# Transformer layer: stick-breaking and windowed attention, then product-key expert retrieval

A Trainium2 kernel in raw Bass, and a series of changes to it. Each change is traced through the code, then its result is given.

The kernel works on 1024 rows of 1024 features in 8 tiles of 128 rows, phase by phase, and each phase takes its working buffers in its own ExitStack and runs its engines in an `nc.Block()`. `project` normalises x and makes queries, keys and values, `stick` and `window` compute the two kinds of attention, `mix` adds the residual, and `key_scores` stores the scores against the product keys. In `experts` VectorE picks 128 rows per token, GpSimd gathers rows of `peer_u` and `peer_v` into rings of 8, VectorE forms the dot products, ScalarE scales the identity into diagonals, and TensorE accumulates the weighted rows in PSUM. `finish` adds the residual, normalises, and leaves the tile in `y` for the sync program to store. Within a phase, order between engines comes from semaphores, raised on completion or with `sem_inc`, and awaited with `wait_ge`.

## The inputs

The reference program's inputs, by name, type and shape:

~~~text
x: float32 [1, 1024, 1024]
norm1_g: float32 [1, 1024]
w_in: float32 [1, 1024, 2304]
sb_out_g: float32 [1, 512]
swa_out_g: float32 [1, 512]
swa_sinks: float32 [1, 8]
w_out: float32 [1, 1024, 1024]
norm2_g: float32 [1, 1024]
peer_w_q: float32 [1, 1024, 2048]
peer_keys1: float32 [1, 8, 128, 128]
peer_keys2: float32 [1, 8, 128, 128]
peer_u: float32 [1, 16384, 1024]
peer_v: float32 [1, 16384, 1024]
final_g: float32 [1024]
~~~

## The kernel

This version passes the check below. Parts that the changes do not touch are left out, as marked.

~~~python
from contextlib import ExitStack
import concourse.bass as bass
from concourse import mybir
F32 = mybir.dt.float32
I32 = mybir.dt.int32
U32 = mybir.dt.uint32
ALU = mybir.AluOpType
ACT = mybir.ActivationFunctionType
AX = mybir.AxisListType.X
P = 128
SEQ = 1024
D = 1024
TILES = SEQ // P
CH = D // P
HALF = 512
DH = 64
HEADS = 8
D_SB = HEADS * DH
KV = 2
GRP = HEADS // KV
D_IN = 3 * D_SB + HEADS * DH + 2 * KV * DH
COLS = 256
PH = 8
NK = 128
TOPK = 16
PICKS = PH * TOPK
SIDES = 2 * PH
EPS = 1e-6
LOW = -1.0e30
LOWEST = -3.0e38
GELU_C = 0.7978845608028654
GELU_A = 0.044715
def place(h):
    return (h % 2) * (HEADS // 2) + h // 2
def place4(g):
    return (g % 2) * (GRP // 2) + g // 2
def bcast(ap, shape):
    return ap.to_broadcast(shape)
def constants(nc, ctx, sem):
    def sb(name, shape, dt=F32):
        return ctx.enter_context(nc.sbuf_tensor(name, shape, dt))
# ... lines 42 to 46 left out
    dist_i = sb("dist_i", [P, 2 * P], I32)
    dist = sb("dist", [P, 2 * P])
    blank = sem("blank")
    made = sem("made")
# ... lines 51 to 53 left out
    with nc.Block() as block:
        @block.gpsimd
        def _(pool):
            nc.gpsimd.memset(ident[:], 0.0).then_inc(blank, 1)
            nc.gpsimd.memset(tri[:], 1.0).then_inc(blank, 1)
            nc.gpsimd.memset(ones[:], 1.0).then_inc(blank, 1)
            nc.gpsimd.memset(minus_half[:], -0.5).then_inc(blank, 1)
            nc.gpsimd.iota(dist_i[:], pattern=[[-1, 2 * P]], base=P, channel_multiplier=1).then_inc(dist_ready, 1)
            pool.wait_ge(blank, 4)
            nc.gpsimd.affine_select(out=ident[:], in_=ident[:], compare_op=ALU.not_equal, fill=1.0, base=0,
                                    pattern=[[-1, P]], channel_multiplier=1).then_inc(made, 1)
            nc.gpsimd.affine_select(out=tri[:], in_=tri[:], compare_op=ALU.is_ge, fill=0.0, base=0,
                                    pattern=[[-1, P]], channel_multiplier=1).then_inc(made, 1)
            pool.wait_ge(slope_done, HEADS)
            nc.gpsimd.affine_select(out=bias[:], in_=bias[:], compare_op=ALU.is_ge, fill=LOW, base=P,
                                    pattern=[[0, HEADS], [-1, 2 * P]], channel_multiplier=1).then_inc(cut, 1)
            pool.wait_ge(cut, 1)
            nc.gpsimd.affine_select(out=bias[:], in_=bias[:], compare_op=ALU.is_ge, fill=LOW, base=-1,
                                    pattern=[[0, HEADS], [1, 2 * P]], channel_multiplier=-1).then_inc(cut, 1)
        @block.vector
        def _(dve):
            dve.wait_ge(dist_ready, 1)
            nc.vector.tensor_copy(dist[:], dist_i[:]).then_inc(dist_ready, 1)
            dve.wait_ge(dist_ready, 2)
            for h in range(HEADS):
                at = h // GRP * GRP + place4(h % GRP)
                nc.vector.tensor_scalar(bias[:, at, :], dist[:], -(2.0 ** -(8.0 * (h + 1) / HEADS)), None,
                                        ALU.mult).then_inc(slope_done, 1)
    return ident, tri, ones, bias, minus_half
def project(nc, sem, x, norm1_g, w_in, ident, minus_half, qk_t, sb_v, wq_t, wk_t, sw_v):
    groups = D_IN // COLS
    ring = 4
    XR = 4
    w_view = w_in.rearrange("(c p) n -> p c n", p=P)
    with ExitStack() as ctx:
        xs = ctx.enter_context(nc.sbuf_tensor("pj_x", [P, XR, D], F32))
        xn = ctx.enter_context(nc.sbuf_tensor("pj_xn", [P, 2, D], F32))
        h_t = ctx.enter_context(nc.sbuf_tensor("pj_ht", [P, CH, SEQ], F32))
        w = ctx.enter_context(nc.sbuf_tensor("pj_w", [P, ring, CH, COLS], F32))
        g_t = ctx.enter_context(nc.sbuf_tensor("pj_g", [P, CH], F32))
        ss = ctx.enter_context(nc.sbuf_tensor("pj_ss", [P, TILES], F32))
        ms = ctx.enter_context(nc.sbuf_tensor("pj_ms", [P, TILES], F32))
        rstd = ctx.enter_context(nc.sbuf_tensor("pj_rstd", [P, TILES], F32))
        tp = ctx.enter_context(nc.psum_tensor("pj_tp", [P, 2, CH, P], F32))
        acc = ctx.enter_context(nc.psum_tensor("pj_acc", [P, 4, HALF], F32))
# ... lines 99 to 128 left out
        with nc.Block() as block:
            @block.sync
            def _(sp):
                with nc.allow_non_contiguous_dma(reason="one gain per feature, 4 KB in all"):
                    sp.dma_start(g_t[:], norm1_g.rearrange("(c p) -> p c", p=P)).then_inc(g_in, 16)
                for t in range(TILES):
                    if t >= XR:
                        sp.wait_ge(normed, t - XR + 1)
                    sp.dma_start(xs[:, t % XR, :], x[t * P:(t + 1) * P, :]).then_inc(x_in[t], 16)
                for g in range(groups):
                    if g >= ring:
                        sp.wait_ge(acc_full, ends[g - ring])
                    sp.dma_start(w[:, g % ring, :, :], w_view[:, :, g * COLS:(g + 1) * COLS]).then_inc(
                        w_loaded[g % ring], 16)
            @block.scalar
            def _(act):
                for t in range(TILES):
                    act.wait_ge(x_in[t], 16)
                    if t >= 2:
                        act.wait_ge(turned, t - 1)
                    nc.scalar.activation(xn[:, t % 2, :], xs[:, t % XR, :], ACT.Square,
                                         accum_out=ss[:, t:t + 1]).then_inc(squared, 1)
                for n, (_, _, _, _, dest, scale) in enumerate(units):
                    act.wait_ge(acc_full, n + 1)
                    width = dest.shape[-1]
                    nc.scalar.activation(dest, acc[:, n % 4, 0:width], ACT.Copy, scale=scale).then_inc(acc_read, 1)
            @block.gpsimd
            def _(pool):
                for t in range(TILES):
                    pool.wait_ge(mean_done, t + 1)
                    nc.gpsimd.tensor_tensor(rstd[:, t:t + 1], ms[:, t:t + 1], minus_half[:, 0:1], ALU.pow).then_inc(rstd_done, 1)
            @block.vector
            def _(dve):
                def evacuate(t):
                    dve.wait_ge(turned, t + 1)
                    nc.vector.tensor_tensor(h_t[:, :, t * P:(t + 1) * P], tp[:, t % 2, :, :],
                                            bcast(g_t[:, :].unsqueeze(2), [P, CH, P]), ALU.mult).then_inc(ht_ready, 1)
                dve.wait_ge(g_in, 16)
                for t in range(TILES):
                    dve.wait_ge(squared, t + 1)
                    nc.vector.tensor_scalar(ms[:, t:t + 1], ss[:, t:t + 1], 1.0 / D, EPS, ALU.mult,
                                            ALU.add).then_inc(mean_done, 1)
                    dve.wait_ge(rstd_done, t + 1)
                    nc.vector.tensor_scalar(xn[:, t % 2, :], xs[:, t % XR, :], rstd[:, t:t + 1], None,
                                            ALU.mult).then_inc(normed, 1)
                    if t >= 1:
                        evacuate(t - 1)
                evacuate(TILES - 1)
# ... lines 177 to 205 left out
def stick(nc, sem, tri, ones, qk_t, sb_v, mixed):
    steps = [(i, kb) for i in range(TILES) for kb in range(i, -1, -1)]
    W = HEADS * P
    with ExitStack() as ctx:
        lsp = ctx.enter_context(nc.sbuf_tensor("st_l", [P, 2, W], F32))
        zs = ctx.enter_context(nc.sbuf_tensor("st_zs", [P, 3, W], F32))
        soft = ctx.enter_context(nc.sbuf_tensor("st_sp", [P, 3, W], F32))
        later = ctx.enter_context(nc.sbuf_tensor("st_s", [P, 2, W], F32))
        a = ctx.enter_context(nc.sbuf_tensor("st_a", [P, 2, W], F32))
        z = ctx.enter_context(nc.psum_tensor("st_z", [P, 2, W], F32))
        csum = ctx.enter_context(nc.psum_tensor("st_c", [P, W], F32))
        o = ctx.enter_context(nc.psum_tensor("st_o", [P, 2, D_SB], F32))
# ... lines 218 to 231 left out
        def is_sum(n):
            return steps[n][1] < steps[n][0] - 1
        sums = [sum(is_sum(m) for m in range(n + 1)) for n in range(len(steps))]
        def carry_of(n):
            return later[:, n % 2, :] if is_sum(n) else soft[:, (n - 1) % 3, :]
        with nc.Block() as block:
# ... lines 238 to 287 left out
            def _(act):
                def copy(n):
                    act.wait_ge(z_ready, n + 1)
                    if n >= 3:
                        act.wait_ge(diff_done, n - 2)
                    nc.scalar.activation(zs[:, n % 3, :], z[:, n % 2, :], ACT.Copy).then_inc(z_copied, 1)
                def log_terms(n):
                    act.wait_ge(abs_done, n + 1)
                    nc.scalar.activation(lsp[:, n % 2, :], lsp[:, n % 2, :], ACT.Exp, scale=-1.0).then_inc(exp_done, 1)
                    act.wait_ge(exp_done, n + 1)
                    nc.scalar.activation(lsp[:, n % 2, :], lsp[:, n % 2, :], ACT.Ln, bias=1.0).then_inc(log_done, 1)
                def weights(n):
                    i, kb = steps[n]
                    act.wait_ge(diff_done, n + 1)
                    if kb == i:
                        act.wait_ge(diff_cut, i + 1)
                    nc.scalar.activation(a[:, n % 2, :], a[:, n % 2, :], ACT.Exp).then_inc(a_ready, 1)
                copy(0)
                copy(1)
                log_terms(0)
                for n in range(len(steps)):
                    if n + 2 < len(steps):
                        copy(n + 2)
                    if n + 1 < len(steps):
                        log_terms(n + 1)
                    weights(n)
# ... lines 314 to 351 left out
            @block.gpsimd
            def _(pool):
                for n, (i, kb) in enumerate(steps):
                    if kb == i:
                        pool.wait_ge(soft_done, n + 1)
                        cut = soft[:, n % 3, :].rearrange("p (h q) -> p h q", h=HEADS)
                        nc.gpsimd.affine_select(out=cut, in_=cut, compare_op=ALU.is_gt, fill=0.0, base=0,
                                                pattern=[[0, HEADS], [1, P]], channel_multiplier=-1).then_inc(soft_cut, 1)
                        pool.wait_ge(diff_done, n + 1)
                        cut = a[:, n % 2, :].rearrange("p (h q) -> p h q", h=HEADS)
                        nc.gpsimd.affine_select(out=cut, in_=cut, compare_op=ALU.is_gt, fill=LOW, base=0,
                                                pattern=[[0, HEADS], [1, P]], channel_multiplier=-1).then_inc(diff_cut, 1)
def window(nc, sem, sinks, ident, bias, wq_t, wk_t, sw_v, mixed):
    steps = [(i, kv) for i in range(TILES) for kv in range(KV)]
    with ExitStack() as ctx:
        sink_row = ctx.enter_context(nc.sbuf_tensor("wd_sink_row", [P, HEADS], F32))
        sink = ctx.enter_context(nc.sbuf_tensor("wd_sink", [P, HEADS], F32))
        p = ctx.enter_context(nc.sbuf_tensor("wd_p", [P, 2, GRP, 2 * P], F32))
        p_t = ctx.enter_context(nc.sbuf_tensor("wd_pt", [P, 2, GRP, 2, P], F32))
        top = ctx.enter_context(nc.sbuf_tensor("wd_top", [P, 2, GRP], F32))
        peak = ctx.enter_context(nc.sbuf_tensor("wd_peak", [P, 2, GRP], F32))
        neg = ctx.enter_context(nc.sbuf_tensor("wd_neg", [P, 2, GRP], F32))
        sd = ctx.enter_context(nc.sbuf_tensor("wd_sd", [P, 2, GRP], F32))
        es = ctx.enter_context(nc.sbuf_tensor("wd_es", [P, 2, GRP], F32))
        rs = ctx.enter_context(nc.sbuf_tensor("wd_rs", [P, 2, GRP], F32))
        den = ctx.enter_context(nc.sbuf_tensor("wd_den", [P, 2, GRP], F32))
        rden = ctx.enter_context(nc.sbuf_tensor("wd_rden", [P, 2, GRP], F32))
        s = ctx.enter_context(nc.psum_tensor("wd_s", [P, 2, GRP, 2 * P], F32))
        tp = ctx.enter_context(nc.psum_tensor("wd_tp", [P, GRP, 2, P], F32))
        o = ctx.enter_context(nc.psum_tensor("wd_o", [P, 2, HALF], F32))
        sink_in = sem("wd_sink_in")
        s_ready = sem("wd_s_ready")
        biased = sem("wd_biased")
# ... lines 385 to 393 left out
        o_read = sem("wd_o_read")
        def first_key(i):
            return P if i == 0 else 0
        with nc.Block() as block:
            @block.sync
            def _(sp):
                sp.dma_start(sink_row[:], sinks.partition_broadcast(P)).then_inc(sink_in, 16)
            @block.tensor
            def _(pe):
                def scores(n):
                    i, kv = steps[n]
                    k0 = first_key(i)
                    if n >= 2:
                        pe.wait_ge(biased, n - 1)
                    for g in range(GRP):
                        h = kv * GRP + g
                        lo = DH * (h % 2)
                        last = nc.tensor.matmul(s[:, n % 2, place4(g), k0:2 * P], wq_t[lo:lo + DH, h // 2, i * P:(i + 1) * P],
                                                wk_t[lo:lo + DH, kv, (i - 1) * P + k0:(i + 1) * P], start=True, stop=True)
                    last.then_inc(s_ready, 1)
                def turn(n):
                    i, kv = steps[n]
                    pe.wait_ge(p_ready, n + 1)
                    if n >= 1:
                        pe.wait_ge(pt_ready, n)
                    for g in range(GRP):
                        for kb in range(first_key(i) // P, 2):
                            last = nc.tensor.transpose(tp[:, g, kb, :], p[:, n % 2, g, kb * P:(kb + 1) * P], ident[:])
                    last.then_inc(turned, 1)
                def values(n):
                    i, kv = steps[n]
                    pe.wait_ge(pt_ready, n + 1)
                    if n >= 2:
                        pe.wait_ge(o_read, n - 1)
                    for g in range(GRP):
                        k0 = first_key(i) // P
                        for kb in range(k0, 2):
# ... lines 431 to 443 left out
            def _(dve):
                def soften(n):
# ... lines 446 to 459 left out
                    dve.wait_ge(peak_done, n + 1)
                    nc.vector.tensor_scalar(neg[:, b, :], peak[:, b, :], -1.0, None, ALU.mult).then_inc(neg_done, 1)
                    nc.vector.tensor_tensor(sd[:, b, :], sk, peak[:, b, :], ALU.subtract).then_inc(neg_done, 1)
                def read_t(n):
# ... lines 464 to 468 left out
                def finish(n):
# ... lines 470 to 478 left out
                    nc.vector.tensor_tensor(dest.rearrange("p (b a d) -> p a b d", a=2, d=DH),
                                            o[:, b, 0:GRP * DH].rearrange("p (a b d) -> p a b d", a=2, d=DH),
                                            bcast(rden[:, b, :].rearrange("p (a b) -> p a b", a=2).unsqueeze(3),
                                                  [P, 2, GRP // 2, DH]), ALU.mult).then_inc(o_read, 1)
                dve.wait_ge(sink_in, 16)
                nc.vector.tensor_copy(sink[:].rearrange("p (kv a b) -> p kv a b", kv=KV, a=2),
                                      sink_row[:].rearrange("p (kv b a) -> p kv a b", kv=KV, a=2)).then_inc(sink_in, 1)
                dve.wait_ge(sink_in, 17)
                soften(0)
                for n in range(len(steps)):
# ... lines 489 to 496 left out
            def _(act):
                for n, (i, kv) in enumerate(steps):
                    b, k0 = n % 2, first_key(i)
                    act.wait_ge(neg_done, 2 * (n + 1))
                    if n >= 2:
                        act.wait_ge(den_done, n - 1)
                    for g in range(GRP):
                        nc.scalar.activation(p[:, b, g, k0:], p[:, b, g, k0:], ACT.Exp, bias=neg[:, b, g:g + 1],
                                             accum_out=rs[:, b, g:g + 1])
                    nc.scalar.activation(es[:, b, :], sd[:, b, :], ACT.Exp).then_inc(p_ready, 1)
def mix(nc, sem, x, sb_g, sw_g, w_out, norm2_g, ident, minus_half, mixed, x1_dram, x2_dram, x2_t):
    with ExitStack() as ctx:
        w = ctx.enter_context(nc.sbuf_tensor("mx_w", [P, CH, D], F32))
        g1 = ctx.enter_context(nc.sbuf_tensor("mx_g1", [P, D], F32))
        g2 = ctx.enter_context(nc.sbuf_tensor("mx_g2", [P, D], F32))
        xr = ctx.enter_context(nc.sbuf_tensor("mx_xr", [P, 2, D], F32))
        on = ctx.enter_context(nc.sbuf_tensor("mx_on", [P, 2, D], F32))
        m_t = ctx.enter_context(nc.sbuf_tensor("mx_mt", [P, 2, CH, P], F32))
        x1 = ctx.enter_context(nc.sbuf_tensor("mx_x1", [P, 2, D], F32))
        x2 = ctx.enter_context(nc.sbuf_tensor("mx_x2", [P, 2, D], F32))
        hs = ctx.enter_context(nc.sbuf_tensor("mx_hs", [P, 3, 2 * HEADS], F32))
        rs = ctx.enter_context(nc.sbuf_tensor("mx_rs", [P, 3, TILES], F32))
        tp1 = ctx.enter_context(nc.psum_tensor("mx_tp1", [P, CH, P], F32))
        tp2 = ctx.enter_context(nc.psum_tensor("mx_tp2", [P, CH, P], F32))
        y = ctx.enter_context(nc.psum_tensor("mx_y", [P, 2, D], F32))
# ... lines 522 to 542 left out
        NH = 2 * HEADS
        with nc.Block() as block:
# ... lines 545 to 550 left out
            def _(sp):
                sp.dma_start(g1[:, 0:D_SB], sb_g.partition_broadcast(P)).then_inc(g_in, 16)
                sp.dma_start(g1[:, D_SB:D], sw_g.partition_broadcast(P)).then_inc(g_in, 16)
                sp.dma_start(g2[:], norm2_g.partition_broadcast(P)).then_inc(g_in, 16)
                sp.dma_start(w[:], w_out.rearrange("(c p) n -> p c n", p=P)).then_inc(w_in_, 16)
                for t in range(TILES):
                    if t >= 2:
                        sp.wait_ge(x1_ready, t - 1)
                    sp.dma_start(xr[:, t % 2, :], x[t * P:(t + 1) * P, :]).then_inc(x_in[t % 2], 16)
                    if t >= 1:
                        store(sp, t - 1)
                store(sp, TILES - 1)
                for s in range(2):
                    sp.wait_ge(x1_out[s], 16 * (TILES // 2))
                    sp.wait_ge(x2_out[s], 16 * (TILES // 2))
            @block.scalar
            def _(act):
                for t in range(-1, TILES + 1):
                    if t + 1 < TILES:
                        n = t + 1
                        if n >= 2:
                            act.wait_ge(turned, n - 1)
                        nc.scalar.activation(on[:, n % 2, :], mixed[:, n, :], ACT.Square).then_inc(squared, 1)
                        act.wait_ge(turned, n + 1)
                        if n >= 2:
                            act.wait_ge(y_ready, n - 1)
                        nc.scalar.activation(m_t[:, n % 2, :, :], tp1[:], ACT.Copy).then_inc(mt_ready, 1)
                    if 0 <= t < TILES:
                        act.wait_ge(x1_ready, t + 1)
                        if t >= 2:
                            act.wait_ge(turned2, t - 1)
                            act.wait_ge(x2_out[t % 2], 16 * (t // 2))
                        nc.scalar.activation(x2[:, t % 2, :], x1[:, t % 2, :], ACT.Square,
                                             accum_out=rs[:, 0, t:t + 1]).then_inc(squared2, 1)
                    if 0 <= t - 1:
                        act.wait_ge(turned2, t)
                        nc.scalar.activation(x2_t[:, :, (t - 1) * P:t * P], tp2[:], ACT.Copy).then_inc(x2t_ready, 1)
# ... lines 588 to 615 left out
            @block.gpsimd
            def _(pool):
                pool.wait_ge(g_in, 48)
                for t in range(-1, TILES):
                    if t + 1 < TILES:
                        n = t + 1
                        pool.wait_ge(sums, 2 * n + 2)
                        nc.gpsimd.tensor_tensor(hs[:, 2, :], hs[:, 1, :], minus_half[:], ALU.pow).then_inc(head_rstd, 1)
                        pool.wait_ge(scaled, n + 1)
                        nc.gpsimd.tensor_tensor(on[:, n % 2, :], on[:, n % 2, :], g1[:], ALU.mult).then_inc(gained, 1)
                    if t >= 0:
                        pool.wait_ge(mean2, t + 1)
                        nc.gpsimd.tensor_tensor(rs[:, 2, t:t + 1], rs[:, 1, t:t + 1], minus_half[:, 0:1],
                                                ALU.pow).then_inc(rstd2, 1)
                        pool.wait_ge(scaled2, t + 1)
                        nc.gpsimd.tensor_tensor(x2[:, t % 2, :], x2[:, t % 2, :], g2[:], ALU.mult).then_inc(gained2, 1)
            @block.tensor
# ... lines 633 to 661 left out
def key_scores(nc, sem, w_q, keys1, keys2, ident, x2_t, score_dram):
    ring = 3
    w_view = w_q.rearrange("(c p) n -> p c n", p=P)
    with ExitStack() as ctx:
        keys = ctx.enter_context(nc.sbuf_tensor("ks_keys", [P, SIDES, P], F32))
        keys_t = ctx.enter_context(nc.sbuf_tensor("ks_keys_t", [P, SIDES, NK], F32))
        w = ctx.enter_context(nc.sbuf_tensor("ks_w", [P, ring, CH, COLS], F32))
        q_t = ctx.enter_context(nc.sbuf_tensor("ks_qt", [P, 2, HALF], F32))
        out = ctx.enter_context(nc.sbuf_tensor("ks_out", [P, 4, 4, NK], F32))
        tp = ctx.enter_context(nc.psum_tensor("ks_tp", [P, 2, 4, P], F32))
        q = ctx.enter_context(nc.psum_tensor("ks_q", [P, 2, HALF], F32))
        s = ctx.enter_context(nc.psum_tensor("ks_s", [P, 2, 4, NK], F32))
# ... lines 674 to 686 left out
        with nc.Block() as block:
            @block.sync
            def _(sp):
                sp.dma_start(side_view[:, :, 0, :], keys1.rearrange("h n d -> n h d")).then_inc(keys_in, 16)
                sp.dma_start(side_view[:, :, 1, :], keys2.rearrange("h n d -> n h d")).then_inc(keys_in, 16)
                for g in range(groups):
                    if g >= ring:
                        sp.wait_ge(s_ready, 4 * (g - ring + 1))
                    sp.dma_start(w[:, g % ring, :, :], w_view[:, :, g * COLS:(g + 1) * COLS]).then_inc(
                        w_loaded[g % ring], 16)
            @block.gpsimd
            def _(pool):
                for n, (b, hf) in enumerate(units):
                    pool.wait_ge(s_read, n + 1)
                    pool.dma_start(score_view[:, 4 * hf:4 * hf + 4, b, :], out[:, n % 4, :, :]).then_inc(stored[n % 4], 16)
                for k in range(4):
                    pool.wait_ge(stored[k], 16 * (len(units) // 4))
            @block.scalar
            def _(act):
                for n in range(len(units)):
                    act.wait_ge(q_ready, n + 1)
                    if n >= 2:
                        act.wait_ge(s_ready, n - 1)
                    nc.scalar.activation(q_t[:, n % 2, :], q[:, n % 2, :], ACT.Copy).then_inc(qt_ready, 1)
            @block.vector
            def _(dve):
                for k in range(SIDES // 4):
                    dve.wait_ge(turned, k + 1)
                    nc.vector.tensor_copy(keys_t[:, 4 * k:4 * k + 4, :], tp[:, k % 2, :, :]).then_inc(keys_ready, 1)
                for n in range(len(units)):
                    dve.wait_ge(s_ready, n + 1)
                    if n >= 4:
                        dve.wait_ge(stored[n % 4], 16 * (n // 4))
                    nc.vector.tensor_copy(out[:, n % 4, :, :], s[:, n % 2, :, :]).then_inc(s_read, 1)
            @block.tensor
# ... lines 722 to 755 left out
def experts(nc, sem, ident, score_dram, x1_dram, x2_dram, peer_u, peer_v, final_g, out):
    RG = 8
    GROUPS = PICKS // RG
# ... lines 759 to 762 left out
    with ExitStack() as ctx:
        def sb(name, shape, dt=F32):
            return ctx.enter_context(nc.sbuf_tensor(name, shape, dt))
# ... lines 766 to 801 left out
        acc = ctx.enter_context(nc.psum_tensor("ex_acc", [P, D], F32))
        setup = sem("ex_setup")
        gf_in = sem("ex_gf_in")
        sc_in = sem("ex_sc_in")
        x1_in = sem("ex_x1_in")
        x2_in = sem("ex_x2_in")
        stored = sem("ex_stored")
        u_full = [sem(f"ex_u_full{k}") for k in range(RG)]
        v_full = [sem(f"ex_v_full{k}") for k in range(RG)]
# ... lines 811 to 813 left out
        iv_ready = sem("ex_iv_ready")
        picked = sem("ex_picked")
        indexed = sem("ex_indexed")
        chain = sem("ex_chain")
        dot_done = sem("ex_dot")
        hid_ready = sem("ex_hid_ready")
        act_done = sem("ex_act")
        exp_asked = sem("ex_exp_asked")
        gelu_asked = sem("ex_gelu_asked")
        gelu_done = sem("ex_gelu_done")
        wt_ready = sem("ex_wt_ready")
        diag_ready = sem("ex_diag_ready")
        y_ready = sem("ex_y_ready")
        y_squared = sem("ex_y_squared")
        root_asked = sem("ex_root_asked")
        root_done = sem("ex_root_done")
        y_free = sem("ex_y_free")
        y_done = sem("ex_y_done")
        tick = sem("ex_tick")
        def hold(engine, signal, value):
            engine.wait_ge(signal, value)
            engine.sem_inc(tick, 1)
        with nc.Block() as block:
            @block.sync
            def _(sp):
                sp.sem_inc(y_free, 1)
                sp.dma_start(gf[:], final_g.partition_broadcast(P)).then_inc(gf_in, 16)
                sp.dma_start(sc[:].rearrange("p b n -> p (b n)"), score_t[0]).then_inc(sc_in, 16)
                sp.dma_start(x2[:], x2_v[0]).then_inc(x2_in, 16)
                sp.dma_start(x1[:], x1_v[0]).then_inc(x1_in, 16)
                with sp.Fori(0, TILES - 1) as t:
                    sp.wait_ge(picked, t + 1)
                    sp.dma_start(sc[:].rearrange("p b n -> p (b n)"), score_t[bass.ds(t + 1, 1)].squeeze(0)).then_inc(sc_in, 16)
                    sp.wait_ge(hid_ready, t + 1)
                    sp.dma_start(x2[:], x2_v[bass.ds(t + 1, 1)].squeeze(0)).then_inc(x2_in, 16)
                    sp.wait_ge(y_done, t + 1)
                    sp.dma_start(out_v[bass.ds(t, 1)].squeeze(0), y[:]).then_inc(stored, 16)
                    sp.dma_start(x1[:], x1_v[bass.ds(t + 1, 1)].squeeze(0)).then_inc(x1_in, 16)
                    sp.wait_ge(stored, 16 * (t + 1))
                    sp.sem_inc(y_free, 1)
                sp.wait_ge(y_done, TILES)
                sp.dma_start(out_v[TILES - 1], y[:]).then_inc(stored, 16)
                sp.wait_ge(stored, 16 * TILES)
            @block.gpsimd
            def _(pool):
                nc.gpsimd.iota(ramp_i[:], pattern=[[1, TOPK]], base=0, channel_multiplier=0).then_inc(setup, 1)
                nc.gpsimd.memset(zero_i[:], 0).then_inc(setup, 1)
                pool.sem_inc(u_free, RG)
                pool.sem_inc(v_free, RG)
                pool.wait_ge(setup, 2)
                def gathers(t, j, table, ring, stage, full, free, ready):
                    at = t * PICKS + j * RG
                    pool.wait_ge(free, at + RG)
                    nc.gpsimd.tensor_tensor(stage[:], index[:, bass.ds(t % 2, 1), bass.ds(j * RG, RG)].squeeze(1),
                                            zero_i[:], ALU.add).then_inc(ready, 1)
                    hold(pool, ready, t * GROUPS + j + 1)
                    for k in range(RG):
                        nc.gpsimd.indirect_dma_start(
                            out=ring[:, k, :], out_offset=None, in_=table,
                            in_offset=bass.IndirectOffsetOnAxis(ap=stage[:, k:k + 1], axis=0)).then_inc(full[k], 16)
                with pool.Fori(0, TILES) as t:
                    hold(pool, picked, t + 1)
                    with pool.Fori(0, GROUPS) as j:
                        gathers(t, j, peer_u, u, index_u, u_full, u_free, iu_ready)
                    with pool.Fori(0, GROUPS) as j:
                        gathers(t, j, peer_v, v, index_v, v_full, v_free, iv_ready)
                    pool.sem_inc(indexed, 1)
            @block.vector
            def _(dve):
                steps = [0]
                def link(ins, base):
                    steps[0] += 1
                    ins.then_inc(chain, 1)
                    hold(dve, chain, base + steps[0])
                def pick(t, base):
                    hold(dve, sc_in, 16 * (t + 1))
                    for b in range(SIDES):
                        nc.vector.max(half_v[:, b, 0:8], sc[:, b, :])
                    link(nc.vector.drain(), base)
                    for b in range(SIDES):
                        nc.vector.max_index(half_i[:, b, 0:8], half_v[:, b, 0:8], sc[:, b, :])
                        last = nc.vector.match_replace(left[:, b, :], half_v[:, b, 0:8], sc[:, b, :], LOWEST)
# ... lines 896 to 923 left out
                    pos_flat = pos[:].rearrange("p h k -> p (h k)")
                    nc.vector.tensor_scalar(part_i[:, 0, :], pos_flat, 4, None, ALU.logical_shift_right)
                    link(nc.vector.tensor_scalar(part_i[:, 1, :], pos_flat, 15, None, ALU.bitwise_and), base)
                    link(nc.vector.tensor_copy(part_f[:], part_i[:]), base)
                    halves = half_f[:].rearrange("p (h s) k -> p s h k", s=2)
                    for side in range(2):
                        link(nc.vector.tensor_tensor(hit[:], bcast(part_f[:, side, :].unsqueeze(2), [P, PICKS, TOPK]),
                                                     bcast(ramp[:].unsqueeze(1), [P, PICKS, TOPK]), ALU.is_equal), base)
                        for h in range(PH):
                            hh = hit[:, h * TOPK:(h + 1) * TOPK, :]
# ... lines 934 to 937 left out
                    link(nc.vector.scalar_tensor_tensor(out=index_f[:], in0=row[:, 0, :], scalar=float(NK),
                                                        in1=row[:, 1, :], op0=ALU.mult, op1=ALU.add), base)
                    link(nc.vector.tensor_copy(index[:, bass.ds(t % 2, 1), :].squeeze(1), index_f[:]), base)
                    g3 = gate[:, 0, :].rearrange("p (h k) -> p h k", h=PH)
                    nc.vector.tensor_tensor(g3, best[:], bcast(best[:, :, 0:1], [P, PH, TOPK]),
                                            ALU.subtract).then_inc(exp_asked, 1)
                    hold(dve, act_done, t + 1)
                    link(nc.vector.tensor_reduce(gsum[:, 0, :], g3, AX, ALU.add), base)
                    link(nc.vector.reciprocal(gsum[:, 1, :], gsum[:, 0, :]), base)
                    link(nc.vector.tensor_tensor(gate[:, 1, :].rearrange("p (h k) -> p h k", h=PH), g3,
                                                 bcast(gsum[:, 1, :].unsqueeze(2), [P, PH, TOPK]), ALU.mult), base)
                    dve.sem_inc(picked, 1)
                def dot_group(t, j):
                    at = t * PICKS + j * RG
                    for k in range(RG):
                        dve.wait_ge(u_full[k], 16 * (t * GROUPS + j + 1))
                        nc.vector.tensor_tensor_reduce(out=prod[:], in0=u[:, k, :], in1=x2[:], scale=1.0, scalar=0.0,
                                                       op0=ALU.mult, op1=ALU.add,
                                                       accum_out=dots[:, k:k + 1]).then_inc(u_free, 1)
                        dve.wait_ge(u_free, at + RG + k + 1)
                    nc.vector.tensor_copy(hid[:, bass.ds(j * RG, RG)], dots[:]).then_inc(dot_done, 1)
                    hold(dve, dot_done, t * GROUPS + j + 1)
                def weigh(t, base, has_prev):
                    nc.vector.tensor_tensor(ga[:, 0, :], hid[:], hid[:], ALU.mult).then_inc(hid_ready, 1)
                    dve.wait_ge(hid_ready, t + 1)
                    link(nc.vector.tensor_scalar(ga[:, 1, :], ga[:, 0, :], GELU_A, 1.0, ALU.mult, ALU.add), base)
                    link(nc.vector.tensor_tensor(ga[:, 0, :], ga[:, 1, :], hid[:], ALU.mult), base)
                    nc.vector.tensor_scalar(ga[:, 2, :], ga[:, 0, :], -50.0, None, ALU.max).then_inc(gelu_asked, 1)
                    dve.wait_ge(gelu_done, t + 1)
                    link(nc.vector.tensor_scalar(ga[:, 1, :], ga[:, 3, :], 1.0, None, ALU.add), base)
                    link(nc.vector.reciprocal(ga[:, 0, :], ga[:, 1, :]), base)
                    link(nc.vector.tensor_tensor(ga[:, 1, :], ga[:, 0, :], hid[:], ALU.mult), base)
                    if has_prev:
                        hold(dve, diag_ready, t * PICKS)
                    link(nc.vector.tensor_tensor(wt[:], ga[:, 1, :], gate[:, 1, :], ALU.mult), base)
                    dve.sem_inc(wt_ready, 1)
                def finish(t, base):
                    dve.wait_ge(v_free, (t + 1) * PICKS + RG)
                    dve.wait_ge(x1_in, 16 * (t + 1))
                    dve.wait_ge(y_free, t + 1)
                    nc.vector.tensor_tensor(y[:], acc[:], x1[:], ALU.add).then_inc(y_ready, 1)
                    dve.wait_ge(y_squared, t + 1)
                    nc.vector.tensor_scalar(fs[:, 1:2], fs[:, 0:1], 1.0 / D, EPS, ALU.mult, ALU.add).then_inc(root_asked, 1)
                    dve.wait_ge(root_done, 2 * (t + 1))
                    link(nc.vector.tensor_tensor(fs[:, 4:5], fs[:, 3:4], fs[:, 1:2], ALU.mult), base)
                    link(nc.vector.tensor_tensor(fs[:, 5:6], fs[:, 4:5], fs[:, 3:4], ALU.mult), base)
                    link(nc.vector.tensor_scalar(fs[:, 6:7], fs[:, 5:6], -0.5, 1.5, ALU.mult, ALU.add), base)
                    link(nc.vector.tensor_tensor(fs[:, 7:8], fs[:, 6:7], fs[:, 3:4], ALU.mult), base)
                    link(nc.vector.tensor_scalar(y[:], y[:], fs[:, 7:8], None, ALU.mult), base)
                    nc.vector.tensor_tensor(y[:], y[:], gf[:], ALU.mult).then_inc(y_done, 1)
                dve.wait_ge(setup, 2)
                nc.vector.tensor_copy(ramp[:], ramp_i[:]).then_inc(setup, 1)
                dve.wait_ge(setup, 3)
                dve.wait_ge(gf_in, 16)
                pick(0, 0)
                first = steps[0]
                def tile(t, base, last_tile, has_prev):
                    hold(dve, x2_in, 16 * (t + 1))
                    with dve.Fori(0, GROUPS) as j:
                        dot_group(t, j)
                    weigh(t, base, has_prev)
                    if has_prev:
                        finish(t - 1, base)
                    if not last_tile:
                        pick(t + 1, base)
                tile(0, 0, False, False)
                after_first = steps[0]
# ... lines 1005 to 1014 left out
            def _(act):
                def gate_exp(t):
                    act.wait_ge(exp_asked, t + 1)
                    nc.scalar.activation(gate[:, 0, :], gate[:, 0, :], ACT.Exp).then_inc(act_done, 1)
                def gelu_exp(t):
                    act.wait_ge(gelu_asked, t + 1)
                    nc.scalar.activation(ga[:, 3, :], ga[:, 2, :], ACT.Exp, scale=-2.0 * GELU_C).then_inc(gelu_done, 1)
                def square(t):
                    act.wait_ge(y_ready, t + 1)
                    nc.scalar.activation(ysq[:], y[:], ACT.Square, accum_out=fs[:, 0:1]).then_inc(y_squared, 1)
                    act.wait_ge(root_asked, t + 1)
                    nc.scalar.activation(fs[:, 2:3], fs[:, 1:2], ACT.Ln).then_inc(root_done, 1)
                    act.wait_ge(root_done, 2 * t + 1)
                    nc.scalar.activation(fs[:, 3:4], fs[:, 2:3], ACT.Exp, scale=-0.5).then_inc(root_done, 1)
                def diagonals(t):
                    act.wait_ge(wt_ready, t + 1)
                    with act.Fori(0, GROUPS) as j:
                        at = t * PICKS + j * RG
                        for k in range(RG):
                            act.wait_ge(v_free, at + k + 1)
                            nc.scalar.activation(diag[:, k, :], ident[:], ACT.Copy,
                                                 scale=wt[:, bass.ds(j * RG + k, 1)]).then_inc(diag_ready, 1)
                gate_exp(0)
                gelu_exp(0)
                gate_exp(1)
                diagonals(0)
                with act.Fori(1, TILES - 1) as t:
                    gelu_exp(t)
                    square(t - 1)
                    gate_exp(t + 1)
                    diagonals(t)
                gelu_exp(TILES - 1)
                square(TILES - 2)
                diagonals(TILES - 1)
                square(TILES - 1)
            @block.tensor
            def _(pe):
                def group(t, j, first, last):
                    at = t * PICKS + j * RG
                    for k in range(RG):
                        pe.wait_ge(v_full[k], 16 * (t * GROUPS + j + 1))
                        pe.wait_ge(diag_ready, at + k + 1)
                        for hf in range(2):
                            ins = nc.tensor.matmul(acc[:, hf * HALF:(hf + 1) * HALF], diag[:, k, :],
                                                   v[:, k, hf * HALF:(hf + 1) * HALF],
                                                   start=first and k == 0, stop=last and k == RG - 1)
                        ins.then_inc(v_free, 1)
                def tile(t):
                    group(t, 0, True, False)
                    with pe.Fori(1, GROUPS - 1) as j:
                        group(t, j, False, False)
                    group(t, GROUPS - 1, False, True)
                tile(0)
                with pe.Fori(1, TILES) as t:
                    pe.wait_ge(y_ready, t)
                    tile(t)
def len_of_tile():
    return 6 + 5 + (10 + 2 + 2 * 3 + 2 + 3)
def build(nc, x, norm1_g, w_in, sb_out_g, swa_out_g, swa_sinks, w_out, norm2_g, peer_w_q, peer_keys1, peer_keys2,
          peer_u, peer_v, final_g, out):
    x1_dram = nc.dram_tensor("x1_scratch", (SEQ, D), F32, kind="Internal").ap()
    x2_dram = nc.dram_tensor("x2_scratch", (SEQ, D), F32, kind="Internal").ap()
    score_dram = nc.dram_tensor("score_scratch", (SEQ, SIDES * NK), F32, kind="Internal").ap()
    with ExitStack() as ctx:
        def sem(name):
            return ctx.enter_context(nc.semaphore(name))
        ident, tri, ones, bias, minus_half = constants(nc, ctx, sem)
        with ExitStack() as held:
            mixed = held.enter_context(nc.sbuf_tensor("mixed", [P, TILES, D], F32))
            with ExitStack() as heads:
                def hb(name, shape):
                    return heads.enter_context(nc.sbuf_tensor(name, shape, F32))
# ... lines 1087 to 1094 left out
            x2_t = held.enter_context(nc.sbuf_tensor("x2_t", [P, CH, SEQ], F32))
# ... lines 1096 to 1098 left out
_INS = ["x", "norm1_g", "w_in", "sb_out_g", "swa_out_g", "swa_sinks", "w_out", "norm2_g", "peer_w_q", "peer_keys1",
        "peer_keys2", "peer_u", "peer_v", "final_g"]
def kernel(**inputs):
# ... lines 1102 to 1107 left out
    for name in _INS:
# ... lines 1109 to 1112 left out
        args.append(nc.dram_tensor(f"in_{name}", a.shape, _mybir.dt.from_np(a.dtype), kind="ExternalInput").ap())
    result = nc.dram_tensor("out_0", (SEQ, D), _mybir.dt.float32, kind="ExternalOutput").ap()
# ... lines 1115 to 1118 left out
~~~

## The check

Each version is built for the chip and then run in the instruction-level simulator with its race detector on. The run must end, and the outputs must be finite and agree with the reference within bounds. A version can fail by a data race (a PSUM bank conflict among them), a semaphore race, a deadlock, NaN or inf, wrong values, a read of memory that it has not written, or a refusal by the build. The simulator fills memory that was never written with NaN and refuses most reads of bytes that still belong to an earlier tile.

## Change 1, to the kernel above

~~~diff
--- before.py
+++ after.py
@@ -827,7 +827,6 @@
         y_squared = sem("ex_y_squared")
         root_asked = sem("ex_root_asked")
         root_done = sem("ex_root_done")
-        y_free = sem("ex_y_free")
         y_done = sem("ex_y_done")
         tick = sem("ex_tick")
         def hold(engine, signal, value):
@@ -836,7 +835,6 @@
         with nc.Block() as block:
             @block.sync
             def _(sp):
-                sp.sem_inc(y_free, 1)
                 sp.dma_start(gf[:], final_g.partition_broadcast(P)).then_inc(gf_in, 16)
                 sp.dma_start(sc[:].rearrange("p b n -> p (b n)"), score_t[0]).then_inc(sc_in, 16)
                 sp.dma_start(x2[:], x2_v[0]).then_inc(x2_in, 16)
@@ -849,8 +847,6 @@
                     sp.wait_ge(y_done, t + 1)
                     sp.dma_start(out_v[bass.ds(t, 1)].squeeze(0), y[:]).then_inc(stored, 16)
                     sp.dma_start(x1[:], x1_v[bass.ds(t + 1, 1)].squeeze(0)).then_inc(x1_in, 16)
-                    sp.wait_ge(stored, 16 * (t + 1))
-                    sp.sem_inc(y_free, 1)
                 sp.wait_ge(y_done, TILES)
                 sp.dma_start(out_v[TILES - 1], y[:]).then_inc(stored, 16)
                 sp.wait_ge(stored, 16 * TILES)
@@ -957,7 +953,7 @@
                         dve.wait_ge(u_free, at + RG + k + 1)
                     nc.vector.tensor_copy(hid[:, bass.ds(j * RG, RG)], dots[:]).then_inc(dot_done, 1)
                     hold(dve, dot_done, t * GROUPS + j + 1)
-                def weigh(t, base, has_prev):
+                def weigh(t, base):
                     nc.vector.tensor_tensor(ga[:, 0, :], hid[:], hid[:], ALU.mult).then_inc(hid_ready, 1)
                     dve.wait_ge(hid_ready, t + 1)
                     link(nc.vector.tensor_scalar(ga[:, 1, :], ga[:, 0, :], GELU_A, 1.0, ALU.mult, ALU.add), base)
@@ -967,14 +963,13 @@
                     link(nc.vector.tensor_scalar(ga[:, 1, :], ga[:, 3, :], 1.0, None, ALU.add), base)
                     link(nc.vector.reciprocal(ga[:, 0, :], ga[:, 1, :]), base)
                     link(nc.vector.tensor_tensor(ga[:, 1, :], ga[:, 0, :], hid[:], ALU.mult), base)
-                    if has_prev:
-                        hold(dve, diag_ready, t * PICKS)
+                    dve.wait_ge(diag_ready, t * PICKS)
                     link(nc.vector.tensor_tensor(wt[:], ga[:, 1, :], gate[:, 1, :], ALU.mult), base)
                     dve.sem_inc(wt_ready, 1)
                 def finish(t, base):
                     dve.wait_ge(v_free, (t + 1) * PICKS + RG)
                     dve.wait_ge(x1_in, 16 * (t + 1))
-                    dve.wait_ge(y_free, t + 1)
+                    dve.wait_ge(stored, 16 * t)
                     nc.vector.tensor_tensor(y[:], acc[:], x1[:], ALU.add).then_inc(y_ready, 1)
                     dve.wait_ge(y_squared, t + 1)
                     nc.vector.tensor_scalar(fs[:, 1:2], fs[:, 0:1], 1.0 / D, EPS, ALU.mult, ALU.add).then_inc(root_asked, 1)
@@ -995,7 +990,7 @@
                     hold(dve, x2_in, 16 * (t + 1))
                     with dve.Fori(0, GROUPS) as j:
                         dot_group(t, j)
-                    weigh(t, base, has_prev)
+                    weigh(t, base)
                     if has_prev:
                         finish(t - 1, base)
                     if not last_tile:
~~~

The change removes the semaphore y_free, has finish wait on stored at 16 * t instead, and makes the wait on diag_ready in weigh an unconditional plain wait without a tick increment. Two things are to be checked: whether every store of y has landed before finish writes y again, and whether the diagonals of the previous tile have finished reading wt before weigh overwrites it.

In the sync loop each store of `y` follows `sp.wait_ge(y_done, t + 1)`, and `y_done` is raised by the last multiply of `finish`. When VectorE stands at `dve.wait_ge(stored, 16 * t)`, `y_done` is t, so only the stores of tiles 0 to t-1 can have been issued, and together they add 16·t. The Trainium skill's page "DMA: Bandwidth & Descriptors" says that only a transfer's full 16 means its data has landed; a sum of 16·t needs the full 16 from all t. Their waits on `picked`, `hid_ready` and `y_done` ask for at most t, which VectorE has already given, so the wait ends. At t = 0 it asks for 0, and no store exists.

`diagonals` reads `wt` in 16 passes of 8 copies, each ending in `.then_inc(diag_ready, 1)`: 128 per tile. Tile t's copies first need `wt_ready` at t + 1, which `weigh` raises after writing `wt`. So `dve.wait_ge(diag_ready, t * PICKS)` is met exactly when all earlier copies have completed, and the write of `wt` stands behind it.

Verdict: it passes the check.

Result: the version passed the check.

## Change 2, to the kernel above

~~~diff
--- before.py
+++ after.py
@@ -836,7 +836,6 @@
         with nc.Block() as block:
             @block.sync
             def _(sp):
-                sp.sem_inc(y_free, 1)
                 sp.dma_start(gf[:], final_g.partition_broadcast(P)).then_inc(gf_in, 16)
                 sp.dma_start(sc[:].rearrange("p b n -> p (b n)"), score_t[0]).then_inc(sc_in, 16)
                 sp.dma_start(x2[:], x2_v[0]).then_inc(x2_in, 16)
~~~

The change removes the increment of y_free that the sync program issues before its first DMA, and leaves the increment inside its loop. Two things are to be checked: whether each store of y has landed before finish writes y again, and whether the wait on y_free at t + 1 in finish can be met for every tile.

In the loop, `sp.sem_inc(y_free, 1)` follows `sp.wait_ge(stored, 16 * (t + 1))`, and pass t has issued t + 1 stores by then. Each unit of `y_free` therefore stands for a store that has landed. `finish` writes `y` behind `dve.wait_ge(y_free, t + 1)`, so no write of `y` can overtake a store still reading it.

With the line before the loop gone, `y_free` is 0 when VectorE enters `finish` for tile 0, which asks for 1. SP would raise it at the end of pass 0. SP gets past `picked` and `hid_ready` at 1 and then stands at `sp.wait_ge(y_done, t + 1)`, needing 1. That unit comes from `nc.vector.tensor_tensor(y[:], y[:], gf[:], ALU.mult).then_inc(y_done, 1)`, the last instruction of the same `finish`, behind the wait on `y_free`.

VectorE waits for SP and SP for VectorE, with both counts at 0. TensorE before tile 1 and ScalarE in `square(0)` need `y_ready` at 1 from the held write of `y`, and GpSimd runs out of `v_free`. This is a deadlock.

Verdict: it deadlocks.

Result: the version deadlocked.

~~~text
DeadlockException: Deadlock detected!
simulate(): machine quiescent with 11 timeline(s) still parked — deadlock:
  Core 0: DVE waits for SP, SP waits for DVE.
  The program has branches, so an instruction said to be still to come may never run.
  Core 0: DVE is stuck at I-5740 (TensorTensor, kernel.py:977): ex_y_free (Sem232) is 0 and must be >= 1. SP I-4957 (EventSemaphore, just before kernel.py:854) would add 1, but comes 4 instructions after I-6805, where SP is stuck.
  Core 0: SP is stuck at I-6805 (FusedRegOps, just before kernel.py:849): ex_y_done (Sem233) is 0 and must be >= 1. DVE I-5771 (TensorTensor, kernel.py:986) would add 1, but comes 18 instructions after I-5740, where DVE is stuck; 2 more instructions would add to it.
[cut]
~~~

## Change 3, to the kernel above

~~~diff
--- before.py
+++ after.py
@@ -849,8 +849,6 @@
                     sp.wait_ge(y_done, t + 1)
                     sp.dma_start(out_v[bass.ds(t, 1)].squeeze(0), y[:]).then_inc(stored, 16)
                     sp.dma_start(x1[:], x1_v[bass.ds(t + 1, 1)].squeeze(0)).then_inc(x1_in, 16)
-                    sp.wait_ge(stored, 16 * (t + 1))
-                    sp.sem_inc(y_free, 1)
                 sp.wait_ge(y_done, TILES)
                 sp.dma_start(out_v[TILES - 1], y[:]).then_inc(stored, 16)
                 sp.wait_ge(stored, 16 * TILES)
~~~

The change removes, from the sync program's loop, the wait on stored and the increment of y_free that followed it, and leaves the one increment before the loop. Two things are to be checked: whether y_free reaches t + 1 for every tile at which finish waits on it, and whether the final wait on stored covers every store of y.

`finish` waits at `dve.wait_ge(y_free, t + 1)`, so tiles 0 to 7 ask for 1 to 8. The sync program gave one unit before its loop and one in each of 7 passes, 8 in all; the diff takes the 7 away. `finish` for tile 0 asks for 1, passes, and its `y` is stored. For tile 1 it asks for 2, while SP's single raise has given 1. VectorE stops before `nc.vector.tensor_tensor(y[:], acc[:], x1[:], ALU.add).then_inc(y_ready, 1)`.

The final `sp.wait_ge(stored, 16 * TILES)` asks for 128. Seven stores in the loop and one after it add 8 · 16 = 128, so the count covers every store, but SP does not reach it.

SP in pass 1 stands at `sp.wait_ge(y_done, t + 1)`, needing 2, and `y_done` is raised at the end of the held `finish`. TensorE before tile 2 and ScalarE in `square(1)` need `y_ready` at 2, which the held add would raise. GpSimd fills the ring of 8 for `v` and waits for `v_free` from TensorE's matmuls. Every engine is parked: a deadlock.

Verdict: it deadlocks.

Result: the version deadlocked.

~~~text
DeadlockException: Deadlock detected!
simulate(): machine quiescent with 11 timeline(s) still parked — deadlock:
  The program has branches, so an instruction said to be still to come may never run.
  Core 0: DVE is stuck at I-5737 (TensorTensor, kernel.py:976): ex_y_free (Sem232) is 1 and must be >= 2. Everything found on this core that adds to it has run; SP I-4924 (EventSemaphore, just before kernel.py:840) is the last in program order.
  Core 0: PE is stuck at I-6854 (FusedRegOps, just before kernel.py:1056): ex_y_ready (Sem228) is 1 and must be >= 2. DVE I-5737 (TensorTensor, kernel.py:976) adds 1 on each pass of its loop, and DVE is stuck in that loop at I-5737; 2 more instructions would add to it.
[cut]
~~~
